# A change to a kernel

A Trainium2 kernel in raw Bass. Each change is traced through the code before it is run; then its result is given, and at the end why.

## The inputs

From the reference program:

~~~python
D_MODEL = 1024
BATCH = 1
SEQ = 256
DEPTH = 2
HEAD_DIM = 64
MIX_WIDTH = D_MODEL
GROUP_WIDTH = MIX_WIDTH // 2
N_HEADS = GROUP_WIDTH // HEAD_DIM
CONV_WIDTH = 31
MOBA_BLOCK = 256
MOBA_TOPK = 3
MOBA_Q_CHUNK = 32
NSA_KV_HEADS = 2
NSA_KV_WIDTH = NSA_KV_HEADS * HEAD_DIM
NSA_CMP_LEN = 32
NSA_CMP_STRIDE = 16
NSA_CMP_HIDDEN = 256
NSA_SEL_BLOCK = 64
NSA_TOPN = 16
NSA_WINDOW = 512
NSA_Q_CHUNK = 64
NSA_FORCE = 1e4
SWA_KV_HEADS = 2
SWA_KV_WIDTH = SWA_KV_HEADS * HEAD_DIM
SWA_WINDOW = 128
BAND_Q_BLOCK = 128
EPS = 1e-6
NEG = -1e30
TINY = 1e-30
EVEN_SIZES = (GROUP_WIDTH, GROUP_WIDTH, GROUP_WIDTH, GROUP_WIDTH, GROUP_WIDTH, GROUP_WIDTH, GROUP_WIDTH)
ODD_SIZES = (GROUP_WIDTH, NSA_KV_WIDTH, NSA_KV_WIDTH, NSA_KV_WIDTH, NSA_KV_WIDTH, NSA_KV_WIDTH,
             NSA_KV_WIDTH, 3 * N_HEADS, GROUP_WIDTH, GROUP_WIDTH, SWA_KV_WIDTH, SWA_KV_WIDTH, GROUP_WIDTH)
EVEN_IN = sum(EVEN_SIZES)
ODD_IN = sum(ODD_SIZES)
CHUNK = 64
MIX_WIDTH_2 = D_MODEL
D_FF = 2816
def setup_inputs(seed=0):
    out = dict(first_inputs(seed))
    for name, value in second_inputs(seed + 1).items():
        if name != "x":
            out[name + "_2"] = value
    return out
def setup_inputs(seed=0):
    import zlib
    import numpy as np
    out = dict(_drawn_inputs(seed))
    spreads = {}
    factors = {'norm_g': 2.797,
     'a_conv_b': 2.84,
     'a_ln_g': 5.279,
     'a_ln_b': 6.472,
     'b_qnorm_g': 8.0,
     'b_knorm_g': 8.0,
     'c_qnorm_g': 8.0,
     'c_knorm_cmp_g': 43.163,
     'c_knorm_slc_g': 8.0,
     'c_knorm_win_g': 8.0,
     'c_pos_k': 8.0,
     'c_pos_v': 43.056,
     'c_k_b1': 8.0,
     'c_k_b2': 35.782,
     'c_v_b1': 42.148,
     'c_v_b2': 25.993,
     'd_qnorm_g': 8.0,
     'd_knorm_g': 8.0,
     'd_sinks': 47.624,
     'a0_2': 20.44,
     'k_k_2': 200.0,
     'ln_x_b_2': 200.0,
     'ffn1_norm_2': 7.391,
     'mix_norm_2': 2.989,
     'w_lora_up_2': 8.0,
     'a_lora_up_2': 4.396,
     'k_a_2': 8.0,
     'r_k_2': 3.867,
     'ln_x_w_2': 45.834,
     'ffn2_norm_2': 7.537}
    for name, (base, spread) in spreads.items():
        noise = np.random.default_rng([zlib.crc32(name.encode()), seed]).standard_normal(out[name].shape)
        drawn = base * np.exp(spread * noise) if base else spread * noise
        out[name] = jnp.asarray(drawn.astype(out[name].dtype))
    for name, factor in factors.items():
        out[name] = (out[name] * factor).astype(out[name].dtype)
    return out
~~~

## The kernel

This version passes the check below. Parts that the changes do not touch are left out, as marked.

~~~python
from contextlib import ExitStack
import numpy as np
import concourse.bass as bass
from concourse import mybir
ALU = mybir.AluOpType
ACT = mybir.ActivationFunctionType
F32 = mybir.dt.float32
F32R = mybir.dt.float32r
AX_X = mybir.AxisListType.X
P = 128
T = 256
D = 1024
KT = D // P
NTT = T // P
DFF = 2816
FT = DFF // P
HD = 64
# ... lines 18 to 21 left out
CH = 64
NCH = T // CH
NS = 2
SS = 2
# ... lines 26 to 32 left out
class Columns:
    def __init__(self):
        self.at, self.n = {}, 0
    def add(self, name, width):
# ... lines 37 to 43 stand in the diff
    PAR.add(_name, _w)
for _l in range(2):
    for _name, _w in [("mu", 14), ("w0", 4), ("a0", 4), ("k_k", 4), ("k_a", 4), ("r_k", 4), ("ln_w", 4),
                      ("ln_b", 4)]:
        PAR.add(f"{_name}{_l}", _w)
CST = Columns()
for _name, _w in [("ident", P), ("ones", P), ("blk", P), ("swap", P), ("eps", 1), ("lneps", 1), ("kkb", 1),
# ... lines 51 to 53 left out
    CST.add(_name, _w)
CST_HEAD = CST.at["SU"][0]
def constants():
    c = np.zeros((P, CST.n), np.float32)
    def put(name, a):
        o, w = CST.at[name]
        c[:, o:o + w] = np.asarray(a, np.float64).reshape(P, w)
    i, j = np.arange(P)[:, None], np.arange(P)[None, :]
    same = lambda s: (i // s) == (j // s)
    put("ident", i == j)
    put("ones", np.ones((P, P)))
    put("blk", same(HD))
    put("BD", same(HD))
    put("swap", (i // HD == j // HD) & ((i % HD + HD // 2) % HD == j % HD))
    put("eps", np.full((P, 1), EPS))
    put("lneps", np.full((P, 1), LNX_EPS))
    put("kkb", np.full((P, 1), 0.5 * np.log(KK_SCALE)))
    row, col = i % CH, np.arange(CH)[None, :]
    put("SU", col > row)
    put("IU", col >= row)
    put("SL", col < row)
    put("M2", (row // 2 == col // 2) & (col > row))
    put("I64", row == col)
    for k in range(INV_STEPS):
        s = 2 << k
        n = np.arange(CH // 2)[None, :]
        put(f"M{2 * s}", (row // (2 * s) == n // s) & (row % (2 * s) < s))
    half = HD // 2
# ... lines 82 to 114 left out
def score_bias():
    slope = np.power(2.0, -8.0 * np.arange(1, NH + 1) / NH)
    b = np.zeros((P, 2, NH, SPAN), np.float32)
    tq = np.concatenate([np.zeros(P), np.full(T, P)])
    key = np.concatenate([np.arange(P), np.arange(T)])
    dist = (np.arange(P)[:, None] + tq[None, :]) - key[None, :]
    for m, window in enumerate((T, P)):
        ok = (dist >= 0) & (dist < window)
        for h in range(NH):
            b[:, m, h] = np.where(ok, -slope[h] * dist, -1e30)
    return b.reshape(P, 2 * NH * SPAN)
def cols_tile(w, cols):
    return w[:, cols].reshape(KT, P, P).transpose(1, 0, 2).reshape(P, D)
def tiles_of(w, lo, n):
    return [cols_tile(w, slice(lo + P * i, lo + P * (i + 1))) for i in range(n)]
# ... lines 130 to 138 left out
    return np.take(a, idx, axis=axis)
def odd_units(x):
# ... lines 141 to 143 left out
    twice = lambda a, g: cols_tile(np.concatenate([a[:, HD * g:HD * (g + 1)]] * 2, 1), slice(0, P))
    one = lambda a: cols_tile(a, slice(0, P))
    gates = np.concatenate([s(7), np.zeros((D, P - 24), np.float32)], 1)
    w1 = lambda a: list(a.reshape(4, 4, P, 256).transpose(0, 2, 1, 3).reshape(4, P, D))
# ... lines 148 to 155 left out
def ffn_units(x, which, l):
    g, up, dn = (x[f"ffn{which}_w_{n}_2"][l] for n in ("gate", "up", "down"))
    u = []
    for i in range(FT):
        u += tiles_of(g, P * i, 1) + tiles_of(up, P * i, 1) + [dn[P * i:P * (i + 1), :]]
    return u, 3 * FT
RET_ORDER = [0, 2, 1, 3]
def mix_units(x, l):
    w, wo = x["w_in_2"][l], x["w_out_2"][l]
    r, k, v = (tiles_of(w, 512 * i, 4) for i in range(3))
    ret = 1792
    u = tiles_of(w, 1536, 2) + k + r + v + tiles_of(w, ret, 2) + tiles_of(w, ret + 256, 2)
    u += [cols_tile(w, slice(ret + 512 + P * h, ret + 640 + P * h)) for h in RET_ORDER]
# ... lines 169 to 176 stand in the diff
    for kind, l in PLAN:
        u, n = {"even": lambda: even_units(x), "odd": lambda: odd_units(x), "mix": lambda: mix_units(x, l),
                "ffn1": lambda: ffn_units(x, 1, l), "ffn2": lambda: ffn_units(x, 2, l)}[kind]()
        assert n == 3 * TRIPLES[kind]
        units += u + [np.zeros((P, D), np.float32)] * (n - len(u))
    out = np.empty((len(units) // 3, P, 3, D), np.float32)
    for n, u in enumerate(units):
        out[n // 3, :, n % 3, :] = u
    return out.reshape(len(units) // 3, P, 3 * D)
def parameters(x):
    p = np.zeros((P, PAR.n), np.float32)
    def put(name, a):
        o, w = PAR.at[name]
# ... lines 190 to 199 stand in the diff
    put("c_cmp", dup(x["c_knorm_cmp_g"][0])), put("c_slc", dup(x["c_knorm_slc_g"][0]))
    put("c_win", dup(x["c_knorm_win_g"][0])), put("d_q", dup(x["d_qnorm_g"][0])), put("d_k", dup(x["d_knorm_g"][0]))
    put("pos_k", x["c_pos_k"][0].reshape(16, P).T), put("pos_v", x["c_pos_v"][0].reshape(16, P).T)
    put("k_b1", col(x["c_k_b1"][0])), put("v_b1", col(x["c_v_b1"][0])), put("k_b2", dup(x["c_k_b2"][0]))
    put("k_w2", x["c_k_w2"][0].reshape(2, P, HD).transpose(1, 0, 2))
    put("v_w2", x["c_v_w2"][0].reshape(2, P, HD).transpose(1, 0, 2))
    for l in range(2):
        put(f"mu{l}", col(np.concatenate([x["shift_mu_2"][l][1536:], x["shift_mu_2"][l][512:1024],
                                          x["shift_mu_2"][l][:512], x["shift_mu_2"][l][1024:1536]])))
        for n, k in (("w0", "w0_2"), ("a0", "a0_2"), ("k_k", "k_k_2"), ("k_a", "k_a_2"), ("r_k", "r_k_2"),
# ... lines 210 to 215 stand in the diff
def jobs_of(kind):
    F = lambda t, n=2: (t, n, None)
    K = lambda t, tt: (t, 4, tt)
    if kind == "even":
        return [F(i) for i in range(0, 16, 2)] + [K(16, 0), K(16, 1)] + [F(i) for i in range(20, 28, 2)]
    if kind == "odd":
        return [F(0), F(2), K(4, 0), K(4, 1), F(16), F(18, 1)] + [F(i) for i in range(19, 35, 2)]
    return [F(i) for i in range(0, 18, 2)] + [K(18, 0), K(18, 1), F(22), F(24)]
WOUT = {"even": (28, EVEN_OUT), "odd": (35, list(range(8))), "mix": (26, [4, 5, 6, 7, 0, 1, 2, 3])}
HEADNORMS = {"even": [(4, 512), (5, 512), (6, 512), (7, 512)],
             "odd": [(4, 512), (5, 256), (6, 512), (7, 512), (8, 512), (9, 512)]}
def split_plan(kind):
    last = {}
    for n, (first, tiles, _) in enumerate(jobs_of(kind)):
# ... lines 230 to 232 left out
    ready = [sum(q < RING or last[tiles[q - RING]] < n for q in range(len(tiles))) for n in range(len(jobs_of(kind)))]
    return tiles, last, ready
SPLIT = {kind: split_plan(kind) for kind in ("even", "odd", "mix")}
PHASES = []
_tr = _jb = _ff = _hn = 0
for _kind, _l in PLAN:
    PHASES.append((_kind, _l, _tr, _jb, _ff, _hn))
    _tr += TRIPLES[_kind]
    if _kind.startswith("ffn"):
        _ff += FT
    else:
        _jb += len(jobs_of(_kind))
        _hn += len(HEADNORMS.get(_kind, ()))
N_TRIPLES = _tr
def tiles_before(n):
    return sum(len(SPLIT[p[0]][0]) for p in PHASES[:n] if p[0] in SPLIT)
def attention_units(kind):
    u = []
    if kind == "even":
# ... lines 252 to 254 left out
    for j in range(4):
        for s, (key, v) in enumerate((("slc", 0), ("win", P))):
            for e in range(2):
                u.append(("qc", j, e, key, v + e * HD, 0, 4 * e + j, s + 1, j, s == 0, False))
    for j in range(4):
        for e in range(2):
            u.append(("qd", j, e, "swa", 2 * P + e * HD, 1, 4 * e + j, None, 4 + j, True, True))
# ... lines 262 to 268 stand in the diff
            return ctx.enter_context(nc.sbuf_tensor(name, [P, *shape], F32))
        def flat(ap):
            return ap.rearrange("p a b -> p (a b)")
        names = {}
        def sem(name):
            if name not in names:
                names[name] = ctx.enter_context(nc.semaphore(name))
            return names[name]
        PS = ctx.enter_context(nc.psum_tensor("PS", [P, 8, 512], F32))
        Wr = sb("weight_ring", NS * 3, KT, P)
        X = sb("x_res", NTT, D)
        YT = sb("yT", KT, T)
        PARt = sb("params", PAR.n)
        CSTt = sb("consts", CST.n)
        sg = sb("silu_gate", SS, T)
# ... lines 284 to 289 stand in the diff
            return PARt[:, o + lo:o + (w if n is None else lo + n)]
        def cst(name, lo=0, n=None):
# ... lines 292 to 294 left out
        ARENA = 34400
        with nc.sbuf_tensor("arena", [P, ARENA], F32) as arena:
            pass
        def split(name, *shape):
            return [ctx.enter_context(nc.sbuf_tensor(name + part, [P, *shape], F32R)) for part in ("_hi", "_lo")]
        Wh, Wl = split("w", SS * 3, KT, P)
        Hh, Hl = split("hT", KT, T)
        Ah, Al = split("act", SS, T)
        PROJ_END = 2 * (RING * D + KT * T)
        SPLIT_END = PROJ_END + 2 * SS * T
        place = [0]
        def at(*shape):
# ... lines 307 to 310 left out
            a = arena[:, o:o + n]
# ... lines 312 to 316 left out
        HTt = arena[:, SPLIT_END:SPLIT_END + KT * T].rearrange("p (k t) -> p k t", k=KT)
# ... lines 318 to 326 left out
        assert place[0] == SPLIT_END
# ... lines 328 to 401 left out
        def half(q):
            return slice(q * CH, (q + 1) * CH)
# ... lines 404 to 407 left out
        aw = AW.rearrange("p a b c d -> p (a b c d)")
        Sst3 = aw[:, 0:3 * 4 * P].rearrange("p (c j n) -> p c j n", c=3, j=4)
# ... lines 410 to 416 stand in the diff
            return ap.unsqueeze(1).broadcast_to([ap.shape[0], n, ap.shape[1]])
        def banks(a, n=2):
# ... lines 419 to 436 left out
        def _(sp):
            for t in range(NTT):
                sp.dma_start(X[:, t, :], x_in[t * P:(t + 1) * P, :]).then_inc(sem("x_loaded"), 16)
            sp.dma_start(CSTt[:, 0:CST_HEAD], csts[:, 0:CST_HEAD]).then_inc(sem("head_loaded"), 16)
            sp.dma_start(PARt[:], params).then_inc(sem("head_loaded"), 16)
            for g in range(NS):
                sp.dma_start(Wr[:, 3 * g:3 * g + 3].rearrange("p a b c -> p (a b c)"), stream[g])\
                  .then_inc(sem(f"w_loaded{g}"), 16)
            used = 0
            for n, (kind, l, tr0, jb0, f0, hn0) in enumerate(PHASES):
                if kind.startswith("ffn"):
                    turns_ = (FT if n + 1 < len(PHASES) else FT - NS) // NS
                    with sp.Fori(0, turns_) as it:
                        for c in range(NS):
                            s = (tr0 + c) % NS
                            sp.wait_ge(sem("dn_lo"), it * NS + (f0 + c + 1))
                            sp.dma_start(Wr[:, 3 * s:3 * s + 3].rearrange("p a b c -> p (a b c)"),
                                         stream[bass.ds(it * NS + (tr0 + c + NS), 1), :, :]
# ... lines 455 to 457 left out
                for i in range(TRIPLES[kind]):
# ... lines 459 to 469 left out
                    sp.dma_start(Wr[:, 3 * s:3 * s + 3].rearrange("p a b c -> p (a b c)"), stream[g])\
                      .then_inc(sem(f"w_loaded{s}"), 16)
            for t in range(NTT):
                sp.wait_ge(sem("out_made"), t + 1)
                sp.dma_start(out[t * P:(t + 1) * P, :], xn[:, t, :]).then_inc(sem("out_stored"), 16)
            sp.wait_ge(sem("out_stored"), 16 * NTT)
        HEAD = 16 * 2
        CONSTS = 16 * 4
        def arena_free(n):
# ... lines 479 to 484 stand in the diff
            pool.memset(SC.rearrange("p a b c d -> p (a b c d)"), 0.0).then_inc(sem("zeros_made"), 1)
            pool.wait_ge(sem("x_loaded"), 16 * NTT)
            pool.wait_ge(sem(f"w_loaded{NS - 1}"), 16)
            pool.dma_start(CSTt[:, CST_HEAD:], csts[:, CST_HEAD:]).then_inc(sem("const_loaded"), 16)
            pool.dma_start(FULL_BIAS.rearrange("p a b -> p (a b)"), bias_in[:, 0:NH * SPAN]).then_inc(sem("const_loaded"), 16)
            pool.dma_start(SINK, sinks.broadcast_to([P, NH])).then_inc(sem("const_loaded"), 16)
            pool.dma_start(VB2, vb2.broadcast_to([P, HD])).then_inc(sem("const_loaded"), 16)
            for kind, l, tr0, jb0, f0, hn0 in PHASES:
                if kind == "odd":
# ... lines 494 to 508 stand in the diff
            waited = [0]
            def tile_ready(tile):
                while waited[0] <= tile // 3:
                    g = waited[0]
                    pe.wait_ge(sem(f"w_loaded{g % NS}"), 16 * (g // NS + 1))
                    waited[0] += 1
            def unit(tile):
# ... lines 516 to 523 stand in the diff
                                               xn[:, t, kk * P:(kk + 1) * P], ident)
                        ins.then_inc(sem("xT_made"), 1)
            def hT_ready(n, k):
                if k in (0, KT // 2):
                    pe.wait_ge(sem("hT_lo"), 4 * n + (2 if k == 0 else 4))
            def three_passes(out, w, x, start, stop):
                for i, (a, b) in enumerate(((0, 0), (0, 1), (1, 0))):
                    ins = pe.matmul(out, w[a], x[b], start=(start and i == 0), stop=(stop and i == 2))
                return ins
            def job(kind, tr0, jb0, n):
                first, tiles, tt = jobs_of(kind)[n]
                base = 3 * tr0
                b = n % 4
                phase = [p[2] for p in PHASES].index(tr0)
# ... lines 538 to 544 left out
                if tt is None:
                    for i in range(tiles):
# ... lines 547 to 549 left out
                        for k in range(KT):
                            if n == 0 and i == 0:
                                hT_ready(phase, k)
                            ins = three_passes(PS[:, b, i * T:(i + 1) * T], (Wh[:, u, k, :], Wl[:, u, k, :]),
                                               (Hh[:, k, :], Hl[:, k, :]), k == 0, k == KT - 1)
                else:
                    i = 0
                    while i < tiles:
                        u = (q + i) % RING
                        r = min(tiles - i, RING - u)
                        for k in range(KT):
                            cols = slice(tt * P, (tt + 1) * P)
                            ins = three_passes(PS[:, b, i * P:(i + r) * P], (Hh[:, k, cols], Hl[:, k, cols]),
                                               (Wh[:, u:u + r, k, :], Wl[:, u:u + r, k, :]), k == 0, k == KT - 1)
                        i += r
                ins.then_inc(sem("job_made"), 1)
# ... lines 566 to 572 left out
            def attention(kind, qs, ks, cmp_step):
                units = attention_units(kind)
                u0, p0, n = UNIT0[kind], PAIR0[kind], len(units)
                for s in range(n + 3):
                    if s < n:
                        qn, j, e, kn, v, m, h, gate, pair, first, last = units[s]
                        rows = slice(e * HD, (e + 1) * HD)
# ... lines 580 to 630 left out
            def even_layer(tr0, jb0, hn0, n):
# ... lines 632 to 655 left out
                out_projection("even", tr0, n, y_wait)
# ... lines 657 to 732 left out
            def ffn(tr0, f0, n):
                def gate_up(i):
                    s = i % SS
                    for part in range(2):
                        if i == 0:
                            pe.wait_ge(sem("gu_lo"), 2 * f0 + part + 1)
# ... lines 739 to 744 left out
                    ins.then_inc(sem("gu_made"), 1)
                def down(i, start, stop):
                    s = i % SS
                    w = [a[:, 3 * s + 2].rearrange("p a b -> p (a b)") for a in (Wh, Wl)]
                    for t in range(NTT):
                        for half in range(2):
                            cols = slice(half * 512, (half + 1) * 512)
# ... lines 752 to 757 left out
                    if not stop:
                        ins.then_inc(sem("down_made"), 1)
# ... lines 760 to 775 left out
                pe.wait_ge(sem("dn_lo"), f0 + FT)
                pe.wait_ge(sem("act_lo"), f0 + FT)
                down(FT - 1, False, True)
                pe.wait_ge(sem("acc_made"), 4 * n + 4)
                pe.sem_inc(sem("down_made"), 1)
                waited[0] = tr0 + FT
            def mixer(l, tr0, jb0, n):
# ... lines 783 to 786 left out
                pe.wait_ge(sem("lora_loaded"), 16 * (l + 1))
                pe.wait_ge(sem("lora_in"), l + 1)
# ... lines 789 to 826 left out
                for j in range(2):
                    for c2 in range(NTT):
                        cc = slice(c2 * P, (c2 + 1) * P)
                        for e in range(2):
                            rows = slice(e * HD, (e + 1) * HD)
# ... lines 832 to 842 left out
                for c in range(3):
                    c2, q = c // 2, c % 2
                    b = (2, 3, 0)[c]
                    rows = slice(q * CH, (q + 1) * CH)
# ... lines 847 to 854 left out
                for e in range(2):
                    rows = slice(e * HD, (e + 1) * HD)
# ... lines 857 to 879 left out
                for g in range(2):
                    cc = slice(g * P, (g + 1) * P)
                    for i, (lhs, rhs) in enumerate(prods):
# ... lines 883 to 888 left out
                        for j in range(4):
                            o = j * CH
                            for q in range(2):
                                tokens = slice(g * P + q * CH, g * P + (q + 1) * CH)
                                for e in range(2):
                                    rows = slice(e * HD, (e + 1) * HD)
# ... lines 895 to 1016 left out
                out_projection("mix", tr0, n, y_wait)
            for n, (kind, l, tr0, jb0, f0, hn0) in enumerate(PHASES):
                transposes_in(n)
                if kind == "even":
                    even_layer(tr0, jb0, hn0, n)
                elif kind == "odd":
                    odd_layer(tr0, jb0, hn0, n)
                elif kind == "mix":
# ... lines 1025 to 1028 left out
        def _(act):
# ... lines 1030 to 1032 left out
            def rstd(n):
                act.preload_act_table_set("natural_log_exp_and_others")
                for t in range(NTT):
                    if n:
                        act.wait_ge(sem("x_made"), 4 * (n - 1) + 2 * t + 2)
                    elif t == 0:
                        act.wait_ge(sem("x_loaded"), 16 * NTT)
                    done.wait(done(act.activation(flat(HTt[:, 4 * t:4 * t + 4, :]), X[:, t, :], ACT.Square,
                                                  accum_out=stat[:, t:t + 1])))
                    done.wait(done(act.activation(stat[:, 2 + t:3 + t], stat[:, t:t + 1], ACT.Ln,
                                                  scale=1.0 / D, bias=cst("eps"))))
                    act.activation(stat[:, 4 + t:5 + t], stat[:, 2 + t:3 + t], ACT.Exp, scale=-0.5)\
# ... lines 1045 to 1053 stand in the diff
                for q in range(now["done"], count):
                    tile = 3 * now["tr0"] + tiles[q]
                    act.wait_ge(sem(f"w_loaded{tile // 3 % NS}"), 16 * (tile // 3 // NS + 1))
                    if q >= RING:
                        act.wait_ge(sem("job_made"), now["jb0"] + last[tiles[q - RING]] + 1)
                    act.activation(Wh[:, q % RING], Wr[:, tile % (3 * NS)], ACT.Copy).then_inc(sem("tile_hi"), 1)
                now["done"] = max(now["done"], count)
            def projections_ahead(n):
# ... lines 1062 to 1068 stand in the diff
                    act.wait_ge(sem("y_mix_made"), before[1] + 1)
                now.update(kind=kind, tr0=tr0, jb0=jb0, done=0)
                split_to(1)
            def job_made(jb0, n):
                split_to(SPLIT[now["kind"]][2][n])
                act.wait_ge(sem("job_made"), jb0 + n + 1)
                return PS[:, n % 4, :]
            def square_and_copy(jb0, hn0, n, i, dst, width=512):
                ps = job_made(jb0, n)
                act.activation(sq[:, i, 0:width], ps[:, 0:width], ACT.Square).then_inc(sem("sq_made"), 1)
                act.activation(dst, ps[:, 0:width], ACT.Copy).then_inc(sem("job_out"), 1)
# ... lines 1080 to 1109 left out
            def even_layer(jb0, hn0):
# ... lines 1111 to 1120 left out
                for n in range(8, 10):
                    act.activation(V[:, n - 8, :], job_made(jb0, n), ACT.Copy).then_inc(sem("job_out"), 1)
                act.preload_act_table_set("natural_log_exp_and_others")
                headnorms("even", hn0, range(4))
                for n in range(10, 14):
                    dst = ZB if n < 12 else ZA
                    j = 2 * (n % 2)
                    act.activation(flat(dst[:, j:j + 2, :]), job_made(jb0, n), ACT.Silu).then_inc(sem("job_out"), 1)
# ... lines 1129 to 1139 left out
            def odd_layer(jb0, hn0):
                act.wait_ge(sem("const_loaded"), CONSTS)
                for n in range(2):
                    ps = job_made(jb0, n).rearrange("p (g t) -> p g t", g=2)
                    act.activation(X2[0:HD, n, :, :], ps[0:HD], ACT.Copy)
                    act.activation(X2[HD:P, n, :, 0:T - 1], ps[HD:P, :, 1:T], ACT.Copy).then_inc(sem("job_out"), 1)
# ... lines 1146 to 1171 left out
                for n in range(10, 14):
                    dst = ZA if n < 12 else ZB
                    j = 2 * (n % 2)
                    act.activation(flat(dst[:, j:j + 2, :]), job_made(jb0, n), ACT.Silu).then_inc(sem("job_out"), 1)
# ... lines 1176 to 1179 left out
                def hook(s):
                    if s == 2:
                        act.wait_ge(sem("pct_made"), 1)
                        act.activation(flat(PcT), PS[:, 2, :], ACT.Copy).then_inc(sem("pct_copied"), 1)
                attention("odd", hook)
            def split_gu(tr0, f0, i, it=None, parts=(0, 1)):
                g = tr0 + i
                act.wait_ge(sem(f"w_loaded{g % NS}"), turns(it, 16 * FLOOP // NS, 16 * (g // NS + 1)))
                if f0 + i >= SS:
                    act.wait_ge(sem("gu_made"), turns(it, FLOOP, f0 + i - SS + 1))
# ... lines 1190 to 1192 left out
            def split_down(tr0, f0, i, it=None):
                if f0 + i >= SS:
                    act.wait_ge(sem("down_made"), turns(it, FLOOP, f0 + i - SS + 1))
# ... lines 1196 to 1204 left out
            def ffn(tr0, f0):
# ... lines 1206 to 1208 left out
                def step(i, it=None):
                    s = i % SS
                    act.wait_ge(sem("gu_made"), turns(it, FLOOP, f0 + i + 1))
                    act.activation(sg[:, s, :], PS[:, 4 + s, 0:T], ACT.Silu).then_inc(sem("silu_made"), 1)
                    act.wait_ge(sem("act_made"), turns(it, FLOOP, f0 + i + 1))
                    act.activation(Ah[:, s, :], aT[:, s, :], ACT.Copy).then_inc(sem("act_hi"), 1)
# ... lines 1215 to 1226 left out
            def mixer(l, jb0):
                act.wait_ge(sem("const_loaded"), CONSTS)
                def raw_copy(n):
# ... lines 1230 to 1232 left out
                    act.activation(raw[:, n % 2, :, 1:T + 1], ps, ACT.Copy).then_inc(sem("job_out"), 1)
# ... lines 1234 to 1238 left out
                act.activation(sgd[:, :], wg[:, 1, :], ACT.Sigmoid).then_inc(sem("lora_in"), 1)
# ... lines 1240 to 1253 left out
                act.activation(flat(gS), banks(4), ACT.Copy).then_inc(sem("g_copied"), 1)
# ... lines 1255 to 1267 left out
                for n, dst in ((7, qR), (8, kR)):
                    act.activation(flat(dst), job_made(jb0, n), ACT.Copy).then_inc(sem("job_out"), 1)
                for n in (9, 10):
                    act.activation(Vret[:, n - 9, :], job_made(jb0, n), ACT.Copy).then_inc(sem("job_out"), 1)
# ... lines 1272 to 1275 left out
                for i, dst in enumerate((None, Btok, Ktok, Vtok)):
                    act.wait_ge(sem("tok_made"), 4 * l + i + 1)
                    b = 4 + 2 * (i % 2)
                    for c2 in range(NTT):
                        if dst is None:
                            ins = act.activation(heads_first(c2), PS[:, b + c2, :].rearrange("p (h n) -> p h n", n=HD),
                                                 ACT.Copy)
                        else:
                            ins = act.activation(dst[:, c2, :], PS[:, b + c2, :], ACT.Copy)
                    ins.then_inc(sem("tok_copied"), 1)
                act.wait_ge(sem("kw_made"), l + 1)
                act.activation(flat(Kwtok), PS[:, 1, :], ACT.Copy).then_inc(sem("kw_copied"), 1)
                act.preload_act_table_set("natural_log_exp_and_others")
                for e in range(2):
                    act.wait_ge(sem("oret_made"), 2 * l + e + 1)
                    act.activation(flat(Osq[:, 2 * e:2 * e + 2, :]), PS[:, e, :], ACT.Square)
                    ins = act.activation(flat(Oret[:, 2 * e:2 * e + 2, :]), PS[:, e, :], ACT.Copy)
# ... lines 1293 to 1295 left out
                for g in range(2):
                    act.wait_ge(sem("w1_made"), 2 * l + g + 1)
                    for q in range(2):
                        ins = act.activation(AW[half(q), g, :, 1, :],
                                             PS[half(q), 2 * g + q, :].rearrange("p (h n) -> p h n", n=HD), ACT.Copy)
                    ins.then_inc(sem("w1_copied"), 1)
                for s in range(INV_STEPS):
                    for g in range(2):
                        act.wait_ge(sem("yi_made"), 2 * (INV_STEPS * l + s) + g + 1)
                        act.activation(flat(YI[:, g]), PS[:, g, :], ACT.Copy).then_inc(sem("yi_copied"), 1)
                for g in range(2):
                    act.wait_ge(sem("au_made"), 2 * l + g + 1)
                    act.activation(AU[g][half(0)].rearrange("p a (h n) -> p a h n", n=HD),
                                   banks(4 * g)[half(0)].rearrange("p (h a n) -> p a h n", a=2, n=HD), ACT.Copy)\
                       .then_inc(sem("au_copied"), 1)
                for g in range(2):
                    act.wait_ge(sem("yl_made"), 2 * l + 2)
                    tokens = Yl[:, :, g * P:(g + 1) * P].rearrange("p j (q t) -> p j q t", q=2)
                    act.activation(tokens, chunks_of(4, g), ACT.Copy).then_inc(sem("yl_copied"), 1)
                act.wait_ge(sem("y_centred"), l + 1)
                act.activation(flat(sw), flat(Yl), ACT.Square).then_inc(sem("ysq_made"), 1)
# ... lines 1317 to 1327 stand in the diff
                elif kind == "odd":
                    odd_layer(jb0, hn0)
                elif kind == "mix":
# ... lines 1331 to 1333 left out
            rstd(len(PHASES))
        @block.vector
        def _(dve):
# ... lines 1337 to 1365 stand in the diff
                for q in range(now["done"], count):
                    tile = 3 * now["tr0"] + tiles[q]
                    dve.wait_ge(sem("tile_hi"), now["before"] + q + 1)
                    dve.tensor_tensor(Wl[:, q % RING], Wr[:, tile % (3 * NS)], Wh[:, q % RING], ALU.subtract)\
# ... lines 1370 to 1373 left out
            def ahead(n):
                kind, l, tr0, jb0, f0, hn0 = PHASES[n]
                if kind.startswith("ffn"):
                    split_gu(tr0, f0, 0, parts=(0,))
                else:
                    now.update(kind=kind, tr0=tr0, done=0, before=tiles_before(n))
                    split_to(1)
            def add_to_x(n, factor):
                for t in range(NTT):
                    for half in range(2):
                        dve.wait_ge(sem("acc_made"), 4 * n + 2 * t + half + 1)
                        cols = slice(half * 512, (half + 1) * 512)
                        dve.scalar_tensor_tensor(X[:, t, cols], PS[:, 2 * t + half, :], factor, X[:, t, cols],
                                                 ALU.mult, ALU.add).then_inc(sem("x_made"), 1)
            def scaled(hn0, i, parts):
                dve.wait_ge(sem("rs_made"), hn0 + i + 1)
                o = 0
                for a, gain in parts:
                    w = a.shape[1]
                    ins = dve.scalar_tensor_tensor(a, a, par(gain), rs[:, i, o:o + w], ALU.mult, ALU.mult)
# ... lines 1394 to 1441 left out
            def even_layer(jb0, hn0):
# ... lines 1443 to 1457 left out
                for n in range(4, 14):
                    split_for(n)
                    for i in {11: [0], 12: [1], 13: [2, 3]}.get(n, []):
                        a, gain = ((Q1, "b_q"), (K1, "b_k"))[i // 2]
# ... lines 1462 to 1469 left out
                dve.wait_ge(sem("const_loaded"), CONSTS)
# ... lines 1471 to 1478 left out
            def odd_layer(jb0, hn0):
                dve.wait_ge(sem("const_loaded"), CONSTS)
# ... lines 1481 to 1494 left out
                done.wait(done(dve.tensor_scalar(kcb[:, 0:NCMP], PS[:, 6, 0:NCMP], par("k_b2"), None, ALU.add)))
# ... lines 1496 to 1500 left out
                for j in range(4):
                    rows = slice(32 * j, 32 * j + 32)
# ... lines 1503 to 1511 left out
                for i in range(2, 6):
                    a, gain = ((Q1, "c_q"), (Q2, "d_q"))[i // 2 - 1]
# ... lines 1514 to 1527 left out
                dve.tensor_tensor(sc, sc, bc(smax, NCMP), ALU.subtract).then_inc(sem("sc_centred"), 1)
# ... lines 1529 to 1542 left out
                dve.tensor_tensor(sc, sc, bc(srec, NCMP), ALU.mult).then_inc(sem("pc_made"), 1)
                dve.wait_ge(sem("job_out"), jb0 + 14)
                attention("odd", lambda p: (p, ZA[:, p, :] if p < 4 else ZB[:, p - 4, :]), lambda s: None)
            def split_gu(tr0, f0, i, it=None, parts=(0, 1)):
                for part in parts:
                    dve.wait_ge(sem("gu_hi"), turns(it, 2 * FLOOP, 2 * (f0 + i) + part + 1))
# ... lines 1549 to 1556 left out
            def ffn(tr0, f0):
# ... lines 1558 to 1560 left out
                def step(i, it=None):
# ... lines 1562 to 1568 left out
                    dve.tensor_tensor(Al[:, s, :], aT[:, s, :], Ah[:, s, :], ALU.subtract).then_inc(sem("act_lo"), 1)
# ... lines 1570 to 1580 left out
            def mixer(l, jb0):
                p_ = lambda name, j: par(f"{name}{l}", j, 1)
                dve.wait_ge(sem("const_loaded"), CONSTS)
                done.wait(done(dve.memset(raw[:, :, :, 0:1], 0.0)))
                def shift(n, dst):
# ... lines 1586 to 1590 left out
                    done.wait(done(dve.tensor_tensor(shifted, r[:, :, 0:T], r[:, :, 1:T + 1], ALU.subtract)))
# ... lines 1592 to 1606 left out
                dve.tensor_tensor(flat(em), flat(csum), flat(sw), ALU.subtract).then_inc(sem("csum_made"), 1)
# ... lines 1608 to 1713 left out
                done.wait(done(dve.tensor_tensor(EM, rep(cst("BD"), 4), bc(chunk_end[:, :, 1], P), ALU.mult)))
                for g in range(2):
                    dve.wait_ge(sem("rp_made"), 2 * l + 2)
                    cc = slice(g * P, (g + 1) * P)
# ... lines 1718 to 1720 left out
                for c in (1, 2):
# ... lines 1722 to 1724 left out
                    if c == 1:
                        dve.wait_ge(sem("state_made"), 3 * l + 2)
                        done.wait(done(dve.tensor_tensor(EM, rep(cst("BD"), 4), bc(chunk_end[:, :, 2], P), ALU.mult)))
# ... lines 1728 to 1740 left out
                    k = done(dve.tensor_scalar(Yl[:, j, :], Yl[:, j, :], p_("ln_w", j), p_("ln_b", j),
                                               ALU.mult, ALU.add))
                done.wait(k)
# ... lines 1744 to 1750 stand in the diff
                    odd_layer(jb0, hn0)
                elif kind == "mix":
# ... lines 1753 to 1763 stand in the diff
    from concourse.bass_utils import run_bass_kernel_spmd as run
    x = {k: np.asarray(v) for k, v in inputs.items()}
# ... lines 1766 to 1772 stand in the diff
    args = [nc.dram_tensor("in_" + k, v.shape, F32, kind="ExternalInput").ap() for k, v in arrays.items()]
    out = nc.dram_tensor("x_out", (T, D), F32, kind="ExternalOutput").ap()
    build(nc, *args, out)
    return run(nc, [{"in_" + k: v for k, v in arrays.items()}], core_ids=[0]).results[0]["x_out"][None]
~~~

## The check

Each version is built for the chip and then run in the instruction-level simulator with its race detector on. The run must end, and the outputs must be finite and agree with the reference within bounds. A version can fail by a data race, a semaphore race, a deadlock, NaN or inf, wrong values, a read of memory that it has not written, or a refusal by the build. The simulator fills memory that was never written with NaN and refuses most reads of bytes that still belong to an earlier tile. The race detector takes semaphore waits and drains, with what follows from them, as order. Queue order serves between TensorE's matmuls and transposes, except in the row-tile case below; on another engine it does not order a compute instruction's write after an earlier compute instruction's read, whatever the distance. It also counts as data races, when nothing orders them, two engines on one PSUM bank and 32-partition quadrant, reads included; two matmuls from different row tiles of one tiling mode into one bank and quadrant; and two Pool instructions in which different Q7 cores both read or both write the same 16 partitions, the cores being counted from each operand's start partition. A wait on an engine's compute instruction covers its earlier compute instructions. Most reads of SBUF or PSUM bytes last written under another tensor's name are refused, padding included.

## Change 1, to the kernel above

~~~diff
--- before.py
+++ after.py
@@ -37,7 +37,7 @@
         self.at[name] = (self.n, width)
         self.n += width
 PAR = Columns()
-for _name, _w in [("g%d" % i, KT) for i in range(8)] + [
+for _name, _w in [
         ("conv_w", 4 * CONV), ("conv_b", 4), ("a_ln_g", 4), ("a_ln_b", 4), ("b_q", 1), ("b_k", 1),
         ("c_q", 1), ("c_cmp", 1), ("c_slc", 1), ("c_win", 1), ("d_q", 1), ("d_k", 1),
         ("pos_k", 16), ("pos_v", 16), ("k_b1", 2), ("v_b1", 2), ("k_b2", 1), ("k_w2", 128), ("v_w2", 128)]:
@@ -169,8 +169,6 @@
     u += [cols_tile(w, slice(ret + 1024 + P * h, ret + 1152 + P * h)) for h in RET_ORDER]
     return u + row_tiles(wo, [4 + h for h in RET_ORDER] + [0, 1, 2, 3]), 36
 PLAN = [("even", 0), ("odd", 0)] + [(k, l) for l in range(2) for k in ("ffn1", "mix", "ffn2")]
-NORM_ROW = {("even", 0): 0, ("odd", 0): 1, ("ffn1", 0): 2, ("ffn1", 1): 3, ("mix", 0): 4, ("mix", 1): 5,
-            ("ffn2", 0): 6, ("ffn2", 1): 7}
 TRIPLES = {"even": 12, "odd": 15, "ffn1": FT, "ffn2": FT, "mix": 12}
 def weight_stream(x):
     units = []
@@ -190,10 +188,6 @@
         p[:, o:o + w] = a.reshape(P, w)
     col = lambda v: v.reshape(-1, P).T
     dup = lambda v: np.concatenate([v, v])[:, None]
-    gains = [x["norm_g"][0], x["norm_g"][1], x["ffn1_norm_2"][0], x["ffn1_norm_2"][1], x["mix_norm_2"][0],
-             x["mix_norm_2"][1], x["ffn2_norm_2"][0], x["ffn2_norm_2"][1]]
-    for i, g in enumerate(gains):
-        put(f"g{i}", col(g))
     put("conv_w", x["a_conv_w"][0].reshape(CONV, 4, P).transpose(2, 0, 1))
     put("conv_b", col(x["a_conv_b"][0])), put("a_ln_g", col(x["a_ln_g"][0])), put("a_ln_b", col(x["a_ln_b"][0]))
     put("b_q", dup(x["b_qnorm_g"][0])), put("b_k", dup(x["b_knorm_g"][0])), put("c_q", dup(x["c_qnorm_g"][0]))
@@ -210,6 +204,10 @@
                      ("ln_w", "ln_x_w_2"), ("ln_b", "ln_x_b_2")):
             put(f"{n}{l}", col(x[k][l].reshape(512)))
     return p
+def norm_gains(x):
+    of = {"even": "norm_g", "odd": "norm_g", "ffn1": "ffn1_norm_2", "mix": "mix_norm_2", "ffn2": "ffn2_norm_2"}
+    rows = [x[of[kind]][1 if kind == "odd" else l] for kind, l in PLAN]
+    return np.stack(rows + [x["final_norm_2"]])
 def lora_weights(x):
     wa = np.concatenate([x["w_lora_up_2"], x["a_lora_up_2"]], 1)
     return np.concatenate([wa, x["g_lora_up_2"]], 2)
@@ -262,7 +260,7 @@
     return u
 UNIT0 = {"even": 0, "odd": NH}
 PAIR0 = {"even": 0, "odd": 4}
-def build(nc, x_in, stream, params, csts, bias_in, lora_in, final_g, vb2, sinks, out):
+def build(nc, x_in, stream, params, csts, bias_in, lora_in, gains_in, vb2, sinks, out):
     ctx = ExitStack()
     with ctx:
         def sb(name, *shape):
@@ -284,6 +282,7 @@
         aT = sb("ffn_act", SS, T)
         lora = sb("lora", 2 * 512)
         stat = sb("stat", 8)
+        G = sb("norm_gain", D)
         xn = YT.rearrange("p a b -> p (a b)").rearrange("p (t d) -> p t d", t=NTT)
         def par(name, lo=0, n=None):
             o, w = PAR.at[name]
@@ -410,7 +409,6 @@
         EM = aw[:, 3 * 4 * P:4 * 4 * P].rearrange("p (j n) -> p j n", j=4)
         RpT = rS
         Yl = kh
-        FG = arena[:, SPLIT_END + KT * T:SPLIT_END + KT * T + D]
         def bc(ap, n):
             return ap.unsqueeze(2).broadcast_to([ap.shape[0], ap.shape[1], n])
         def rep(ap, n):
@@ -479,6 +477,11 @@
             return n - 1 if n and PHASES[n - 1][0].startswith("ffn") else n
         @block.gpsimd
         def _(pool):
+            def gain(n):
+                if n:
+                    pool.wait_ge(sem("xn_made"), 4 * n)
+                pool.dma_start(G[:], gains_in[n:n + 1, :].broadcast_to([P, D])).then_inc(sem("gain_loaded"), 16)
+            gain(0)
             pool.memset(hpad[:, :, 0:CONV - 1], 0.0)
             pool.memset(hidv.rearrange("p a b c d -> p (a b c d)"), 0.0)
             pool.memset(VCB.rearrange("p a b c -> p (a b c)"), 0.0)
@@ -494,15 +497,15 @@
                     pool.wait_ge(sem("job_made"), jb0 + len(jobs_of(kind)))
                     pool.dma_start(WIN_BIAS.rearrange("p a b -> p (a b)"), bias_in[:, NH * SPAN:])\
                         .then_inc(sem("window_loaded"), 16)
-            for l in range(2):
-                n = [i for i, p in enumerate(PHASES) if p[:2] == ("mix", l)]
-                if n:
-                    pool.wait_ge(sem("const_loaded"), CONSTS)
-                    if arena_free(n[0]):
-                        pool.wait_ge(sem("x_made"), 4 * arena_free(n[0]))
-                    pool.dma_start(lora[:], lora_in[l]).then_inc(sem("lora_loaded"), 16)
-            pool.wait_ge(sem("x_made"), 4 * arena_free(len(PHASES)))
-            pool.dma_start(FG, final_g.broadcast_to([P, D])).then_inc(sem("gain_loaded"), 16)
+            for n in range(1, len(PHASES) + 1):
+                gain(n)
+                for l in range(2):
+                    m = [i for i, p in enumerate(PHASES) if p[:2] == ("mix", l)][0]
+                    if n == arena_free(m):
+                        if l == 0:
+                            pool.wait_ge(sem("const_loaded"), CONSTS)
+                        pool.wait_ge(sem("x_made"), 4 * n)
+                        pool.dma_start(lora[:], lora_in[l]).then_inc(sem("lora_loaded"), 16)
         @block.tensor
         def _(pe):
             pe.wait_ge(sem("head_loaded"), HEAD)
@@ -516,8 +519,8 @@
                 return Wr[:, tile % (3 * NS)]
             def transposes_in(n):
                 for t in range(NTT):
-                    pe.wait_ge(sem("xn_made"), 2 * n + t + 1)
                     for half in range(2):
+                        pe.wait_ge(sem("xn_made"), 4 * n + 2 * t + half + 1)
                         for k in range(4):
                             kk = 4 * half + k
                             ins = pe.transpose(PS[:, 4 + 2 * t + half, k * P:(k + 1) * P],
@@ -1045,9 +1048,10 @@
                        .then_inc(sem("rstd_made"), 1)
             def hT_split(n):
                 for i in range(4):
-                    act.wait_ge(sem("hT_made"), 4 * n + i + 1)
+                    act.wait_ge(sem("xT_made"), 4 * n + i + 1)
                     half, cols = slice(4 * (i % 2), 4 * (i % 2) + 4), slice((i // 2) * P, (i // 2 + 1) * P)
-                    act.activation(Hh[:, half, cols], HTt[:, half, cols], ACT.Copy).then_inc(sem("hT_hi"), 1)
+                    act.activation(Hh[:, half, cols], PS[:, 4 + i, :].rearrange("p (k t) -> p k t", k=4), ACT.Copy)\
+                       .then_inc(sem("hT_hi"), 1)
             now = {}
             def split_to(count):
                 tiles, last, _ = SPLIT[now["kind"]]
@@ -1062,7 +1066,7 @@
                 kind, l, tr0, jb0, f0, hn0 = PHASES[n]
                 before = PHASES[n - 1] if n else None
                 if before and before[0].startswith("ffn"):
-                    act.wait_ge(sem("down_made"), before[4] + FT - 1)
+                    act.wait_ge(sem("gu_made"), before[4] + FT)
                 elif before and before[0] == "even":
                     act.wait_ge(sem("y_conv_made"), 1)
                 elif before:
@@ -1317,11 +1321,14 @@
                 act.wait_ge(sem("gn_sum"), 2 * l + 2)
                 inv_root(flat(aS), banks(6), 1.0 / HD, cst("lneps")).then_inc(sem("gn_rs_made"), 1)
             for n, (kind, l, tr0, jb0, f0, hn0) in enumerate(PHASES):
-                rstd(n)
+                if n == 0:
+                    rstd(n)
                 if kind.startswith("ffn"):
                     ffn_ahead(tr0, f0, n)
                 else:
                     projections_ahead(n)
+                if n:
+                    rstd(n)
                 hT_split(n)
                 if kind == "even":
                     even_layer(jb0, hn0)
@@ -1337,29 +1344,21 @@
             dve.wait_ge(sem("head_loaded"), HEAD)
             dve.wait_ge(sem("zeros_made"), 1)
             done = Steps(dve, "dve_step")
-            def normed(n, gain):
+            def normed(n):
+                dve.wait_ge(sem("gain_loaded"), 16 * (n + 1))
                 for t in range(NTT):
                     dve.wait_ge(sem("rstd_made"), 2 * n + t + 1)
-                    dve.tensor_scalar(xn[:, t, :], X[:, t, :], stat[:, 4 + t:5 + t], None, ALU.mult)\
-                       .then_inc(sem("xn_made"), 1)
-                def part(i):
-                    return slice(4 * (i % 2), 4 * (i % 2) + 4), slice((i // 2) * P, (i // 2 + 1) * P)
-                def gained(i):
-                    half, cols = part(i)
-                    dve.wait_ge(sem("xT_made"), 4 * n + i + 1)
-                    dve.tensor_tensor(HTt[:, half, cols], PS[:, 4 + i, :].rearrange("p (k t) -> p k t", k=4),
-                                      bc(par(gain, 4 * (i % 2), 4), P), ALU.mult).then_inc(sem("hT_made"), 1)
-                def low(i):
-                    half, cols = part(i)
+                    for half in range(2):
+                        cols = slice(half * 512, (half + 1) * 512)
+                        dve.scalar_tensor_tensor(xn[:, t, cols], X[:, t, cols], stat[:, 4 + t:5 + t], G[:, cols],
+                                                 ALU.mult, ALU.mult).then_inc(sem("xn_made"), 1)
+                if n == 0:
+                    ahead(n)
+                for i in (0, 2, 1, 3):
+                    half, cols = slice(4 * (i % 2), 4 * (i % 2) + 4), slice((i // 2) * P, (i // 2 + 1) * P)
                     dve.wait_ge(sem("hT_hi"), 4 * n + i + 1)
-                    dve.tensor_tensor(Hl[:, half, cols], HTt[:, half, cols], Hh[:, half, cols], ALU.subtract)\
-                       .then_inc(sem("hT_lo"), 1)
-                gained(0), gained(1), gained(2)
-                ahead(n)
-                low(0), low(2)
-                gained(3)
-                low(1), low(3)
-                dve.wait_ge(sem("hT_lo"), 4 * n + 4)
+                    dve.tensor_tensor(Hl[:, half, cols], PS[:, 4 + i, :].rearrange("p (k t) -> p k t", k=4),
+                                      Hh[:, half, cols], ALU.subtract).then_inc(sem("hT_lo"), 1)
             now = {}
             def split_to(count):
                 tiles, last, _ = SPLIT[now["kind"]]
@@ -1744,7 +1743,7 @@
                 done.wait(done(dve.tensor_tensor(flat(Yl), flat(Yl), flat(vS), ALU.add)))
                 dve.tensor_tensor(flat(YT[:, 0:4, :]), flat(Yl), flat(gS), ALU.mult).then_inc(sem("y_mix_made"), 1)
             for n, (kind, l, tr0, jb0, f0, hn0) in enumerate(PHASES):
-                normed(n, f"g{NORM_ROW[kind, l]}")
+                normed(n)
                 if kind == "even":
                     even_layer(jb0, hn0)
                 elif kind == "odd":
@@ -1753,11 +1752,13 @@
                     mixer(l, jb0)
                 else:
                     ffn(tr0, f0)
+                if n + 1 < len(PHASES):
+                    ahead(n + 1)
                 add_to_x(n, 0.5 if kind.startswith("ffn") else 1.0)
-            dve.wait_ge(sem("gain_loaded"), 16)
+            dve.wait_ge(sem("gain_loaded"), 16 * (len(PHASES) + 1))
             for t in range(NTT):
                 dve.wait_ge(sem("rstd_made"), 2 * len(PHASES) + t + 1)
-                dve.scalar_tensor_tensor(xn[:, t, :], X[:, t, :], stat[:, 4 + t:5 + t], FG, ALU.mult, ALU.mult)\
+                dve.scalar_tensor_tensor(xn[:, t, :], X[:, t, :], stat[:, 4 + t:5 + t], G[:], ALU.mult, ALU.mult)\
                    .then_inc(sem("out_made"), 1)
 def kernel(**inputs):
     import concourse.bacc as bacc
@@ -1766,7 +1767,7 @@
     nc = bacc.Bacc("TRN2", target_bir_lowering=False, num_devices=1)
     arrays = {
         "x_in": x["x"][0], "stream": weight_stream(x), "params": parameters(x), "csts": constants(),
-        "bias_in": score_bias(), "lora_in": lora_weights(x), "final_g": x["final_norm_2"][None, :],
+        "bias_in": score_bias(), "lora_in": lora_weights(x), "gains_in": norm_gains(x),
         "vb2": x["c_v_b2"], "sinks": x["d_sinks"],
     }
     arrays = {k: np.ascontiguousarray(v) for k, v in arrays.items()}
~~~

### Trace

**1. The hunks in order.**
- PAR: g0 to g7 dropped, 64 columns fewer.
- NORM_ROW removed.
- parameters(): the gain puts removed.
- norm_gains(): a new DRAM array `gains_in`, one row per phase plus the final row.
- build(): `final_g` becomes `gains_in`.
- `G = sb("norm_gain", D)` is a new SBUF tensor, and the arena view FG is dropped.
- Pool: `gain(n)` waits on `xn_made`, loads G and increments `gain_loaded`. `gain(0)` comes first. The lora loop and FG load become one loop over n = 1..8, placed after the loop over PHASES.
- PE: `transposes_in` waits per half, four `xn_made` a phase.
- ACT: `hT_split` reads PS banks 4 to 7 on `xT_made`. `projections_ahead` waits `gu_made`. For n > 0, `rstd(n)` follows the ahead call.
- DVE: `normed` multiplies by G, reads PS directly for Hl, and drops its closing `hT_lo` wait. `ahead(n + 1)` moves before `add_to_x`. The final scale uses G.
- kernel(): passes `gains_in`.

**2. PAR names.** Is any g column still read? The only printed reader was `normed(n, f"g{NORM_ROW[kind, l]}")`, and it is replaced by `normed(n)`. `parameters` no longer puts them. This is consistent.

**3. norm_gains.** PLAN has 8 entries. Even takes norm_g[0], odd takes norm_g[1], and the others take `[l]`. Adding `final_norm_2` gives 9 rows of 1024. The old code indexed `[None, :]`, so that vector is 1-D and np.stack accepts it. Row n matches phase n, and row 8 is the final norm.

**4. Space.** G adds 4096 bytes a partition and PAR gives back 256. The printed big items are the arena 137600, Wr 24576, X and YT 8192 each, lora and G 4096 each, sg and aT 2048 each, and PAR about 2.1 KB. These make about 193 KB (decimal). CST adds about 16.8 KB, against about 212,800 usable bytes. The margin is about 3,000 bytes.

**5. Reuse of G.** `gain(n)` waits `xn_made >= 4 * n`. Phase n-1 makes four increments (t = 0, 1 and half = 0, 1), so the total is 4n after it, and all reads of row n-1 are complete. At n = 8 the wait is 32, and 8 phases give 32. One load is in flight at a time, since load n+1 needs `xn_made` from a DVE that has passed `16 * (n + 1)`. Neither a data race nor a semaphore race follows.

**6. When is gain(1) issued?** Pool's program is read in order:
- `gain(0)`, the memsets, and the const_loaded DMAs.
- `for kind, l, tr0, jb0, f0, hn0 in PHASES: if kind == "odd": pool.wait_ge(sem("job_made"), jb0 + len(jobs_of(kind)))`, then the WIN_BIAS load.
- Only after this whole loop, at the outer indentation, `for n in range(1, len(PHASES) + 1): gain(n)`.

The value waited for comes from the job lists. Even has 8 + 2 + 4 = 14 jobs, so odd's jb0 is 14. Odd has F(0), F(2), two K, F(16), F(18, 1) and eight more, which is 14. Pool therefore waits for `job_made >= 28` before it reaches `gain(1)`.

**7. Can job_made reach 28 without gain(1)?**
- Even's jobs bring `job_made` to 14. That phase uses row 0 and `gain_loaded` = 16, so it can run.
- DVE then enters `normed(1)`, whose first line is `dve.wait_ge(sem("gain_loaded"), 16 * (n + 1))`, a wait for 32.
- `gain_loaded` is incremented only inside `gain`; the old FG increment is deleted. It stands at 16.
- PE's `transposes_in(1)` waits `xn_made >= 4 + 0 + 0 + 1 = 5`. The counter stands at 4, because DVE has not written phase 1's xn.
- PE's queue is in order, so odd's `job` calls come after these transposes. They would also need `hT_lo >= 6` through `hT_ready(1, 0)`. `job_made` stays at 14.

The cycle is Pool on `job_made` 28, PE on `xn_made` 5, DVE on `gain_loaded` 32, and back to Pool. ACT stops with them at `xT_made >= 5`, and SP on the ring. The old code had no such edge, since the only gain load was for the final norm and the lora loads are needed first in phase 3.

**8. Could another line break the cycle?** The hunk's context puts the `job_made` wait directly in the PHASES loop under `if kind == "odd"`. The new loop is indented at the level of the removed `for l in range(2)`, outside it. Nothing issues row 1 earlier.

**9. PSUM in hT_split and the DVE subtract.** ACT reads bank 4+i, then DVE reads it after `hT_hi >= 4n + i + 1`. In the order 0, 2, 1, 3, ACT has left each bank before DVE enters it. PE's gate_up writes bank 4 in ffn. If its omitted lines call `hT_ready`, the value 4n+2 covers the subtract that reads bank 4. Each DVE instruction has one PSUM input, which is legal.

**10. ACT's earlier split.** `gu_made >= before[4] + FT` means that every gate/up matmul has finished. `split_to(1)` writes only Wh[:, 0], the gate tile of slot 0, whose last reader was i = 20. This closes. The waits inside `ffn_ahead` are left out.

**11. DVE's ahead(n + 1) before add_to_x.** It waits for ACT's hi copy, and ACT now makes that copy before `rstd(n + 1)`, so `x_made` is not needed on the printed lines. The SP release waits for out-projection triples are left out. Whatever they are, they do not relieve step 7.

**12. Weighing.** The only certain fault is the cycle of step 7. It is met at the start of phase 1 on every schedule, before any output exists. Phase 0 shows no earlier race in the printed lines. The forecast is that the run stops with Pool, DVE, PE and ACT all waiting.

Verdict before the run: it deadlocks (chance of passing: 2 in 100).

### Result

The version deadlocked.

~~~text
DeadlockException: Deadlock detected!
simulate(): machine quiescent with 41 timeline(s) still parked — deadlock:
  core 0 I-1200: parked on SemWait { wait: SyncWait { sync_type: semaphore, id: 114, ant_name: Some("xn_made"), wait_mode: sem_ge_imm, wait_value: Some(5), wait_reg: None }, receive_overhead_ns: 29 }
  core 0 I-301: parked on SemWait {
~~~

## Trying a fix

Steps 6 and 7 found this fault. `I-1200`, parked on `xn_made` at 5, is phase 1's first transpose wait; the text then cuts off. A repair must issue `gain(1)` before Pool's wait for `job_made` at 28, without repeating it in the later loop.

~~~diff
--- before.py
+++ after.py
@@ -493,4 +493,5 @@
             pool.dma_start(SINK, sinks.broadcast_to([P, NH])).then_inc(sem("const_loaded"), 16)
             pool.dma_start(VB2, vb2.broadcast_to([P, HD])).then_inc(sem("const_loaded"), 16)
+            gain(1)
             for kind, l, tr0, jb0, f0, hn0 in PHASES:
                 if kind == "odd":
@@ -498,5 +499,5 @@
                     pool.dma_start(WIN_BIAS.rearrange("p a b -> p (a b)"), bias_in[:, NH * SPAN:])\
                         .then_inc(sem("window_loaded"), 16)
-            for n in range(1, len(PHASES) + 1):
+            for n in range(2, len(PHASES) + 1):
                 gain(n)
                 for l in range(2):
~~~

`gain(1)` waits only for `xn_made` at 4, which phase 0 supplies, so `gain_loaded` can reach 32 before Pool waits for odd's jobs. Each row is still loaded once, nine in all, ending at 144. The lora loads fall at n = 2 and n = 5, so the shortened loop keeps both. Space is unchanged. The remaining risk is a fault hidden by the early stop, chiefly in the earlier weight splits, whose release lines are partly left out. Chance of passing: 80 in 100.

The patched version passed the check.

The pass confirms that the run ends with matching values once `gain(1)` precedes the wait for `job_made`; the patched version was not run on a chip. The patch cures the fault, since the missing load is really issued, and gives up no part of the change. It moves one load ahead of one wait, and the lora loads stay at n = 2 and n = 5. No hunk was tested alone.

## Why change 1 failed

A semaphore wait holds back everything behind it in its own queue, so a load may not stand behind a wait for work that cannot be done without that load. The rule follows from the engines' in-order queues.

The old Pool order was harmless, because no row was needed before that wait: per-phase gains came from `par(gain, ...)`, and the one gain load served the final norm.

By the code a chip would hang too, since each semaphore value is missing on every schedule (not run).

The trace in hindsight. The forecast of a deadlock was right, and steps 6 and 7, which decided it, hold. Step 4's total recounts to 192,932 bytes without CST, and the program did reach the simulator. The patched version's pass settles, for the simulator, the doubts of steps 9, 10 and 11, since it keeps those lines: the PSUM reads by ACT and DVE, the early `split_to(1)`, and `ahead(n + 1)` before `add_to_x`. Steps 9 to 11 leaned partly on left-out lines and said so.

To carry over. When a load that each phase needs is added to a queue that already holds waits, list that queue's instructions in program order and check that no wait before the load for phase n needs work that depends, directly or through other engines, on that load. A wait for work that can finish without the load, and without anything else queued behind the wait, is harmless, whichever phase the work belongs to.
